# Gain broadcast for the first RMSNorm moved to the tensor engine and PSUM, with the start-up load order and issue order rearranged

A Trainium2 kernel in Tile, reviewed for correctness before it was run.

## The reference

~~~python
import math
import jax, jax.numpy as jnp
from jax import lax
import numpy as np
D_MODEL = 1024
BATCH = 1
SEQ = 1024
DEPTH = 1
CHUNK = 64
Q_BLOCK = 128
POOL_WINDOWS = (2, 4, 8, 16)
N_POOL_GROUPS = len(POOL_WINDOWS)
POOL_GROUP_DIM = D_MODEL // 8
POOL_DIM = N_POOL_GROUPS * POOL_GROUP_DIM
N_HEADS = 8
HEAD_DIM = D_MODEL // 16
V_HEAD_DIM = 2 * HEAD_DIM
QK_DIM = N_HEADS * 2 * HEAD_DIM
V_DIM = N_HEADS * V_HEAD_DIM
IN_DIM = POOL_DIM + 2 * QK_DIM + V_DIM
D_FF = 4 * D_MODEL
N_BRANCHES = 2
EPS = 1e-6
kernel_name = "hybrid_pool_diffattn_gated_encoder"
def rmsnorm(x, g):
    xf = x.astype(jnp.float32)
    y = xf * lax.rsqrt(jnp.mean(xf * xf, axis=-1, keepdims=True) + EPS)
    return (y * g.astype(jnp.float32)).astype(x.dtype)
def head_rmsnorm(x, g):
    xf = x.astype(jnp.float32)
    return xf * lax.rsqrt(jnp.mean(xf * xf, axis=-1, keepdims=True) + EPS) * g.astype(jnp.float32)
def alibi_slopes(n):
    return jnp.asarray(np.array([2.0 ** (-8.0 * (i + 1) / n) for i in range(n)], dtype=np.float32))
def pool_mixer(u, w_grp, scale):
    B, S, _ = u.shape
    uf = u.astype(jnp.float32).reshape(B, S, N_POOL_GROUPS, POOL_GROUP_DIM)
    csum = jnp.pad(jnp.cumsum(uf, axis=1), ((0, 0), (1, 0), (0, 0), (0, 0)))
    t = jnp.arange(S)
    pooled = []
    for g, w in enumerate(POOL_WINDOWS):
        lo = jnp.maximum(t + 1 - w, 0)
        win_sum = csum[:, 1:, g] - csum[:, lo, g]
        cnt = (t + 1 - lo).astype(jnp.float32)
        pooled.append(win_sum / cnt[None, :, None])
    mixed = jnp.stack(pooled, axis=2) - uf
    y = jnp.einsum('bsgc,gcd->bsgd', mixed, w_grp.astype(jnp.float32))
    return (y.reshape(B, S, POOL_DIM) * scale.astype(jnp.float32)).astype(u.dtype)
def diff_attention(q, k, v, g_q, g_k, lam, g_sub, lambda_init):
    B, S = q.shape[0], q.shape[1]
    qn = head_rmsnorm(q, g_q) * (HEAD_DIM ** -0.5)
    kn = head_rmsnorm(k, g_k)
    vf = v.astype(jnp.float32)
    lam = lam.astype(jnp.float32)
    slopes = alibi_slopes(N_HEADS)
    pos = jnp.arange(S)
    key_chunk = pos // CHUNK
    nb = S // Q_BLOCK
    q_blocks = qn.reshape(B, nb, Q_BLOCK, N_HEADS, 2, HEAD_DIM).transpose(1, 0, 2, 3, 4, 5)
    q_pos = pos.reshape(nb, Q_BLOCK)
    neg = jnp.finfo(jnp.float32).min
    def block(args):
        qblk, qp = args
        s = jnp.einsum('bqhid,bkhid->bihqk', qblk, kn)
        dist = jnp.abs(qp[:, None] - pos[None, :]).astype(jnp.float32)
        bias = -slopes[:, None, None] * dist
        allowed = key_chunk[None, :] <= (qp // CHUNK)[:, None]
        s = jnp.where(allowed, s + bias, neg)
        p = jax.nn.softmax(s, axis=-1)
        a = p[:, 0] - lam * p[:, 1]
        return jnp.einsum('bhqk,bkhe->bqhe', a, vf)
    o = lax.map(block, (q_blocks, q_pos))
    o = o.transpose(1, 0, 2, 3, 4).reshape(B, S, N_HEADS, V_HEAD_DIM)
    o = head_rmsnorm(o, g_sub) * (1.0 - lambda_init)
    return o.reshape(B, S, V_DIM).astype(v.dtype)
def setup_inputs(seed: int = 0) -> dict:
    key = jax.random.key(seed)
    ks = jax.random.split(key, 20)
    f32 = jnp.float32
    def nrm(k, shape, fan_in):
        return jax.random.normal(k, shape, f32) * (fan_in ** -0.5)
    def gain(k, shape):
        return 1.0 + 0.05 * jax.random.normal(k, shape, f32)
    return {
        "x": jax.random.normal(ks[0], (BATCH, SEQ, D_MODEL), f32),
        "g_mix": gain(ks[1], (DEPTH, D_MODEL)),
        "w_in": nrm(ks[2], (DEPTH, D_MODEL, IN_DIM), D_MODEL),
        "w_pool_grp": nrm(ks[3], (DEPTH, N_POOL_GROUPS, POOL_GROUP_DIM, POOL_GROUP_DIM), POOL_GROUP_DIM),
        "pool_scale": gain(ks[4], (DEPTH, POOL_DIM)),
        "g_q": gain(ks[5], (DEPTH, HEAD_DIM)),
        "g_k": gain(ks[6], (DEPTH, HEAD_DIM)),
        "lambda_qk": 0.1 * jax.random.normal(ks[7], (DEPTH, 4, HEAD_DIM), f32),
        "g_sub": gain(ks[8], (DEPTH, V_HEAD_DIM)),
        "w_branch_pool": nrm(ks[9], (DEPTH, POOL_DIM, D_MODEL), POOL_DIM),
        "w_branch_attn": nrm(ks[10], (DEPTH, V_DIM, D_MODEL), V_DIM),
        "w_gate": nrm(ks[11], (DEPTH, D_MODEL, N_BRANCHES * D_MODEL), D_MODEL),
        "b_gate": 0.01 * jax.random.normal(ks[12], (DEPTH, N_BRANCHES * D_MODEL), f32),
        "w_out": nrm(ks[13], (DEPTH, D_MODEL, D_MODEL), D_MODEL),
        "g_ffn": gain(ks[14], (DEPTH, D_MODEL)),
        "w_up": nrm(ks[15], (DEPTH, D_MODEL, D_FF), D_MODEL),
        "w_down": nrm(ks[16], (DEPTH, D_FF, D_MODEL), D_FF),
    }
def reference(x, g_mix, w_in, w_pool_grp, pool_scale, g_q, g_k, lambda_qk, g_sub,
              w_branch_pool, w_branch_attn, w_gate, b_gate, w_out, g_ffn, w_up, w_down):
    B, S, _ = x.shape
    for l in range(DEPTH):
        lambda_init = 0.8 - 0.6 * math.exp(-0.3 * l)
        h = rmsnorm(x, g_mix[l])
        z = h @ w_in[l]
        u_pool = z[..., :POOL_DIM]
        q = z[..., POOL_DIM:POOL_DIM + QK_DIM].reshape(B, S, N_HEADS, 2, HEAD_DIM)
        k = z[..., POOL_DIM + QK_DIM:POOL_DIM + 2 * QK_DIM].reshape(B, S, N_HEADS, 2, HEAD_DIM)
        v = z[..., POOL_DIM + 2 * QK_DIM:].reshape(B, S, N_HEADS, V_HEAD_DIM)
        y_pool = pool_mixer(u_pool, w_pool_grp[l], pool_scale[l])
        lq = lambda_qk[l].astype(jnp.float32)
        lam = jnp.exp(jnp.sum(lq[0] * lq[1])) - jnp.exp(jnp.sum(lq[2] * lq[3])) + lambda_init
        y_attn = diff_attention(q, k, v, g_q[l], g_k[l], lam, g_sub[l], lambda_init)
        gates = jax.nn.sigmoid(h @ w_gate[l] + b_gate[l])
        merged = (gates[..., :D_MODEL] * (y_pool @ w_branch_pool[l])
                  + gates[..., D_MODEL:] * (y_attn @ w_branch_attn[l]))
        x = x + merged @ w_out[l]
        h2 = rmsnorm(x, g_ffn[l])
        x = x + jnp.square(jax.nn.relu(h2 @ w_up[l])) @ w_down[l]
    return x
_drawn_inputs = setup_inputs
def setup_inputs(seed=0):
    import zlib
    import numpy as np
    out = dict(_drawn_inputs(seed))
    spreads = {}
    factors = {'pool_scale': 2.671, 'g_q': 2.828, 'g_k': 2.782, 'g_sub': 2.739, 'b_gate': 8.0}
    for name, (base, spread) in spreads.items():
        noise = np.random.default_rng([zlib.crc32(name.encode()), seed]).standard_normal(out[name].shape)
        drawn = base * np.exp(spread * noise) if base else spread * noise
        out[name] = __import__('jax').numpy.asarray(drawn.astype(out[name].dtype))
    for name, factor in factors.items():
        out[name] = (out[name] * factor).astype(out[name].dtype)
    return out
~~~

## The kernel before

This version passed the check below.

Parts that the change does not touch are left out, as marked.

~~~python
from contextlib import ExitStack, contextmanager
import concourse.bass as bass
import concourse.tile as tile
from concourse import mybir
from concourse.masks import make_identity
from concourse._compat import with_exitstack
F32 = mybir.dt.float32
F32R = mybir.dt.float32r
I32 = mybir.dt.int32
AF = mybir.ActivationFunctionType
ALU = mybir.AluOpType
AX = mybir.AxisListType
PSUM = bass.MemoryType.PSUM
DRAM = bass.MemoryType.DRAM
P = 128
S = 1024
D = 1024
NT = S // P
NK = D // P
H = 8
HD = 64
POOLD = 512
WINDOWS = (2, 4, 8, 16)
EPS = 1e-6
MASKED = 1.0e30
BIG = 3.0e38
LAMBDA_INIT = 0.2
N_U, N_W, N_RAW, N_V = 11, 8, 2, 6
N_FW, N_FR, N_FO = 4, 2, 2
N_Q, N_QN = 3, 2
N_Z, N_S, N_T, N_F = 2, 2, 2, 1
N_YU = 5
N_QKVW = 8 * H
N_AHEAD_B, N_AHEAD_A = 5, 3
PREP_AT = (2, 4, 6, 8)
START = "x0 g w2u n0 w0 w1 x1 w3u p s0p s1 x2 s2p s3 x3"
NX = [-2, -1, 0, 0, 0, 1, 2, 3]
LX = [-2, -2, -2, -2, 0, 0, 1, 1]
FU = 170
N_SC = 8
FIRST_ACT = (
    "sq0 w0h w1h w2h T00h w3h w4h T02h T01h w5h w6h T03h w7h "
    "sq1 sq2 zq00 T10h T12h sq3 T11h sq4 V00h T20h lx T13h T22h T21h T23h zq01 V01h T30h T32h"
)
FIRST_DVE = (
    "hn00 hn01 w2l T00l w3l T02l T01l w6l T03l w7l rs1 hn10 hn11 rs2 zr00 gg lp zm00 T10l hn20 hn21 "
    "ls T12l rs3 T11l rs4 V00l qn00 T20l nl T13l T22l hn30 hn31 hn40 hn41 T21l T23l zr01 V01l T30l T32l"
)
FIRST_PE = "z00 tr10"
G_DIST, G_COLS = 1, 2
O = "B1 C2 H6 D3 R7 E4 F5 W-2 A0"
ORDER = [(w[0], int(w[1:])) for w in O.split()]
G_FIRST, G_Z = 9, 10
LATE = 700
N_OP, N_E1, N_E2, N_R1, N_R2 = 8, 11, 6, 4, 3
@with_exitstack
def encoder_kernel(
    ctx: ExitStack,
    tc: tile.TileContext,
    x: bass.AP,
    g_mix: bass.AP,
    w_in: bass.AP,
    w_pool_grp: bass.AP,
# ... lines 64 to 77 left out
):
# ... lines 79 to 83 left out
    const = ctx.enter_context(tc.tile_pool(name="const", bufs=1))
    units = ctx.enter_context(tc.tile_pool(name="units", bufs=1))
    dram = ctx.enter_context(tc.tile_pool(name="dram", bufs=1, space=DRAM))
    mix = ctx.enter_context(ExitStack())
    hp0 = [mix.enter_context(tc.tile_pool(name=f"hp0{i}", bufs=4)) for i in "ab"]
    hp1 = [mix.enter_context(tc.tile_pool(name=f"hp1{i}", bufs=4)) for i in "ab"]
    wpool = mix.enter_context(tc.tile_pool(name="wpool", bufs=1))
    rpool = mix.enter_context(tc.tile_pool(name="rpool", bufs=N_RAW))
    fp = mix.enter_context(tc.tile_pool(name="fp", bufs=1))
    attn = mix.enter_context(ExitStack())
    fq = attn.enter_context(tc.tile_pool(name="fq", bufs=1))
    up = attn.enter_context(tc.tile_pool(name="up", bufs=N_U))
    ps_z = mix.enter_context(tc.tile_pool(name="ps_z", bufs=N_Z, space=PSUM))
    ps_f = mix.enter_context(tc.tile_pool(name="ps_f", bufs=N_F, space=PSUM))
    hcount = [0, 0]
    def htile(shape, dt, name, th):
        hcount[th] += 1
        return (hp1 if th else hp0)[(hcount[th] - 1) // 4 % 2].tile(shape, dt, tag="H", name=name)
    def ut(shape, dt, name):
        return up.tile(shape, dt, tag="U", name=name)
    def raw(shape, name):
        return rpool.tile(shape, F32, tag="raw", name=name)
    def f(ap):
        return ap.bitcast(F32)
    marks = {}
    def split(hi, lo, src, lo_eng=None, key=None):
        a = nc.scalar.copy(hi, src)
        b = (lo_eng or nc.vector).tensor_tensor(lo, src, f(hi), op=ALU.subtract)
        if key:
            marks[key + "h"], marks[key + "l"] = a.ins, b.ins
        return b
    def queue_behind(ins, first):
        tc.add_manual_dep(
            ins, first.name,
            mybir.DependencyInfo(mybir.DependencyClass.NoSync, mybir.DependencyReason.DATA),
            reason="issue order",
        )
    def in_turn(keys):
        keys = keys.split()
        for a, b in zip(keys, keys[1:]):
            queue_behind(marks[b], marks[a])
    def mm3(ps, lhs_hi, lhs_lo, rhs_hi, rhs_lo, first, last, more=False):
        kw = {"skip_group_check": True} if more else {}
        nc.tensor.matmul(ps, lhs_hi, rhs_hi, start=first, stop=False, **kw)
        nc.tensor.matmul(ps, lhs_hi, rhs_lo, start=False, stop=False, **kw)
        return nc.tensor.matmul(ps, lhs_lo, rhs_hi, start=False, stop=last, **kw).ins
    def wt(shape, name):
        return wpool.tile(shape, F32R, tag="W", name=name, bufs=N_W)
    def fw_tile(shape, name):
        return wpool.tile(shape, F32R, tag="fw", name=name, bufs=N_FW)
    def fo_tile(name):
        return fp.tile([P, 576], F32, tag="fo", name=name, bufs=N_FO)
    def fr_tile(shape, name):
        return fp.tile(shape, F32, tag="fr", name=name, bufs=N_FR)
    def fu_tile(name):
        return fq.tile([P, S], F32, tag="fu", name=name)
# ... lines 140 to 170 left out
    def load_split(src, r0, name, tile_fn):
        rw = raw([P, S], f"r{name}")
        loaded[name] = nc.sync.dma_start(rw, src[r0 : r0 + P, :]).ins
        return split_halves(rw, name, tile_fn)
    def y_scaled(d, rbs):
        rw = wpool.tile([P, S], F32, tag="W", name=f"ry{d}", bufs=N_W)
        nc.sync.dma_start(rw, y_dram[d * P : (d + 1) * P, :])
        n = S // len(rbs)
        for i, rb in enumerate(rbs):
            js = slice(i * n, (i + 1) * n)
            nc.sync.dma_start(rb, r_dram[d][js].partition_broadcast(P))
            nc.vector.scalar_tensor_tensor(rw[:, js], rw[:, js], gs, rb, op0=ALU.mult, op1=ALU.mult)
        return rw
    def pair(t):
        return t[:, 0, :], t[:, 1, :]
    def branch_pool(d, ws, ps_fn):
        gs_ = [gate_half(d, th) for th in range(2)]
        for th in range(2):
            ps = proj_T(ps_fn(f"bp{d}_{th}"), ws, lambda k, th: pair(ypT[k][th]), th, nk=4)
            nc.vector.tensor_tensor(mp[d, th], ps, gs_[th], op=ALU.mult)
    identf = units.tile([P, P], F32, name="identf")
    make_identity(nc, identf)
    mhalf = const.tile([P, NT], F32, name="mhalf")
    nc.gpsimd.memset(mhalf, -0.5)
    ones = units.tile([P, P], F32R, name="ones")
    nc.gpsimd.memset(f(ones), 1.0)
    inv = const.tile([P, 16], F32, name="inv")
    for i in range(16):
        nc.gpsimd.memset(inv[:, i : i + 1], 1.0 / (i + 1))
    cols = const.tile([P, 24], F32, name="cols")
    gs = const.tile([P, 1], F32, name="gs")
    zero = const.tile([P, 1], F32, name="zero")
    y_dram = dram.tile([D, S], F32, name="y_dram")
    r_dram = dram.tile([H, S], F32, name="r_dram")
    p_dram = dram.tile([POOLD, S], F32, name="p_dram")
    g_dram = dram.tile([2 * D, S], F32, name="g_dram")
    yd = dram.tile([S, D], F32, name="yd")
    def rsq(dst, ss, n, c):
        first = nc.vector.tensor_scalar(dst, ss, c, EPS, op0=ALU.mult, op1=ALU.add).ins
        nc.gpsimd.tensor_tensor(dst, dst, mhalf[:, :n], op=ALU.pow)
        return first
    def norm_transpose(xt, gb, t, dst, hn, small, banks, halves=False):
        th, c0 = t // 4, (t % 4) * P
        ss = small.tile([P, 1], F32, tag="ss", name=f"ss{t}", bufs=2)
        rs = small.tile([P, 1], F32, tag="rs", name=f"rs{t}", bufs=2)
        if halves:
            s1 = small.tile([P, 1], F32, tag="ss1", name=f"ss1{t}")
            marks[f"sq{t}"] = nc.scalar.activation(hn[:, 0:512], xt[:, 0:512], AF.Square, accum_out=ss).ins
            nc.vector.tensor_tensor_reduce(
                out=hn[:, 512:D], in0=xt[:, 512:D], in1=xt[:, 512:D],
                scale=1.0, scalar=D * EPS, op0=ALU.mult, op1=ALU.add, accum_out=s1,
            )
            nc.vector.tensor_scalar(rs, s1, ss, 1.0 / D, op0=ALU.add, op1=ALU.mult)
            nc.gpsimd.tensor_tensor(rs, rs, mhalf[:, 0:1], op=ALU.pow)
        else:
            marks[f"sq{t}"] = nc.scalar.activation(hn, xt, AF.Square, accum_out=ss).ins
            marks[f"rs{t}"] = rsq(rs, ss, 1, 1.0 / D)
        for j in range(2):
            js = slice(j * 512, (j + 1) * 512)
            marks[f"hn{t}{j}"] = nc.vector.scalar_tensor_tensor(
                hn[:, js], xt[:, js], rs, gb[:, js], op0=ALU.mult, op1=ALU.mult
            ).ins
            trp, trtag = banks[j % len(banks)]
            ps = trp.tile([P, 512], F32, tag=trtag, name=f"hps{t}_{j}")
            for i in range(4):
                k = 4 * j + i
                marks[f"tr{t}{k}"] = nc.tensor.transpose(
                    ps[:, i * P : (i + 1) * P], hn[:, k * P : (k + 1) * P], identf
                ).ins
            for i in range(2):
                kp = 2 * j + i
                src = ps[:, i * 256 : (i + 1) * 256].rearrange("p (a b) -> p a b", a=2)
                split(
                    dst[kp, th, 0][:, :, c0 : c0 + P], dst[kp, th, 1][:, :, c0 : c0 + P], src, key=f"T{t}{kp}"
                )
    def alloc_T(tile_fn, prefix, th):
        return {
            (kp, th, hl): tile_fn([P, 2, 512], F32R, f"{prefix}{kp}_{th}_{hl}", th)
            for kp in range(NK // 2)
            for hl in range(2)
        }
    with ExitStack() as ph:
        sq_pool = ph.enter_context(tc.tile_pool(name="sq", bufs=1))
        sp = ph.enter_context(tc.tile_pool(name="sp", bufs=1))
        ps_s = ph.enter_context(tc.tile_pool(name="ps_s", bufs=N_S, space=PSUM))
        ps_o = ph.enter_context(tc.tile_pool(name="ps_o", bufs=1, space=PSUM))
        ps_t = ph.enter_context(tc.tile_pool(name="ps_t", bufs=N_T, space=PSUM))
        def s1(shape, dt, name, tag, bufs=1):
            return sq_pool.tile(shape, dt, tag=tag, name=name, bufs=bufs)
        xs = {}
        def utf(shape, name):
            return ut(shape, F32, name)
        def kv_tiles(h):
            K = [ut([P, 2, 512], F32R, f"K{h}_{i}") for i in range(2)]
            V = [ut([P, 4, 2, P], F32R, f"V{h}_{i}") for i in range(2)]
            KV[h] = (K, V)
        def load_x(t):
            xs[t] = ut([P, D], F32, f"x{t}")
            for c in range(0, D, 512 if t == 0 else D):
                e = c + 512 if t == 0 else D
                nc.sync.dma_start(xs[t][:, c:e], x[t * P : (t + 1) * P, c:e])
        w_qkv = w_in[:, POOLD:].rearrange("(kk p) (s c) -> p kk s c", p=P, s=3)
        Wh = {}
        raws = {}
        def load_w(h, kp, raw_fn=raw):
            rw = raw_fn([P, 2, 384], f"rqkv{h}_{kp}")
            for i in range(2):
                marks[f"lw{h}{2 * kp + i}"] = (nc.scalar if h == 0 and kp == 2 else nc.sync).dma_start(
                    rw[:, i, :].rearrange("p (s c) -> p s c", s=3),
                    w_qkv[:, 2 * kp + i, :, h * P : (h + 1) * P],
                ).ins
            raws[h, kp] = rw
        def norm_x(t):
            if t % 4 == 0:
                hT.update(alloc_T(htile, "hT", t // 4))
            if FU >> t & 1:
                hn = fu_tile(f"hn{t}")
            else:
                hn = ut([P, D], F32, f"hn{t}")
            banks = [(ps_t, "tr"), (ps_s, "sc")][: 2 if t < N_SC else 1]
            norm_transpose(xs.pop(t), gmb, t, hT, hn, sp, banks, t == 0)
        def split_w(h, kp, eng):
            rw = raws.pop((h, kp))
            for i in range(2):
                w = wt([P, 2, 384], f"wqkv{h}_{2 * kp + i}")
                split(w[:, 0, :], w[:, 1, :], rw[:, i, :], eng, "" if h else f"w{2 * kp + i}")
                Wh.setdefault(h, []).append(w)
        KV = {}
        hT = {}
        for w in START.split():
            if w[0] == "x":
                load_x(int(w[1]))
            elif w[0] == "n":
                norm_x(int(w[1]))
            elif w[0] == "w":
                load_w(0, int(w[1]), utf if w[2:] else raw)
            elif w[0] == "s":
                split_w(0, int(w[1]), nc.gpsimd if w[2:] else nc.vector)
            elif w[0] == "p":
                gqk = sp.tile([P, 2, HD], F32, name="gqk")
                nc.sync.dma_start(gqk[:, 0, :], g_q[0].partition_broadcast(P))
                nc.sync.dma_start(gqk[:, 1, :], g_k[0].partition_broadcast(P))
                lqk = s1([P, 4, HD], F32, "lqk", "oq")
                nc.sync.dma_start(lqk, lambda_qk[0].partition_broadcast(P))
            elif w[0] == "g":
                gmb = ut([P, D], F32, "gmb")
                nc.scalar.dma_start(gmb, g_mix[0].partition_broadcast(P))
        rows = sp.tile([32, P], F32, name="rows")
        nc.gpsimd.memset(rows, 0.0)
        nc.sync.dma_start(rows[0:16, :], b_gate[0].rearrange("(r p) -> r p", p=P))
        nc.sync.dma_start(rows[16:20, :], pool_scale[0].rearrange("(r p) -> r p", p=P))
        nc.sync.dma_start(rows[20:21, :], g_sub)
        dist = s1([P, S], F32, "dist", "dist")
        def distances():
            di = ut([P, S], I32, "di")
            nc.gpsimd.iota(di, pattern=[[-1, S]], base=S - P, channel_multiplier=1)
            nc.scalar.activation(dist, di, AF.Abs)
            nc.gpsimd.memset(dist[0:64, S - 64 : S], MASKED)
        def columns():
            cols_ps = ps_t.tile([P, 512], F32, tag="tr", name="cols_ps")
            nc.tensor.transpose(cols_ps[:, 0:32], rows, identf[0:32, 0:32])
            nc.vector.tensor_copy(cols, cols_ps[:, 0:24])
            nc.vector.tensor_scalar(gs, cols[:, 20:21], 1.0 - LAMBDA_INIT, None, op0=ALU.mult)
        def small_params():
            marks["gg"] = nc.vector.scalar_tensor_tensor(
                gg, gqk[:, 0, :], HD ** -0.5, gqk[:, 1, :], op0=ALU.mult, op1=ALU.mult
            ).ins
            marks["lp"] = nc.vector.tensor_tensor(lp, lqk[:, 0:4:2, :], lqk[:, 1:4:2, :], op=ALU.mult).ins
            marks["ls"] = nc.vector.tensor_reduce(ls, lp, axis=AX.X, op=ALU.add).ins
            marks["lx"] = nc.scalar.activation(ls, ls, AF.Exp).ins
            marks["nl"] = nc.vector.scalar_tensor_tensor(
                nlam, ls[:, 1:2], -LAMBDA_INIT, ls[:, 0:1], op0=ALU.add, op1=ALU.subtract
            ).ins
        gg = sp.tile([P, HD], F32, name="gg")
        lp = sp.tile([P, 2, HD], F32, name="lp")
        ls = sp.tile([P, 2], F32, name="ls")
        nlam = sp.tile([P, 1], F32, name="nlam")
# ... lines 348 to 350 left out
        SS = {}
        gghs = {}
        def head_start(h):
            gghs[h] = sp.tile([P, HD], F32, tag="ggh", name=f"ggh{h}", bufs=2)
            nc.gpsimd.tensor_scalar(gghs[h], gg, -(2.0 ** (h + 1)), None, op0=ALU.mult)
            kv_tiles(h)
            Zs[h] = sp.tile([P, 2, NT], F32, tag="Z", name=f"Z{h}", bufs=2)
            SS[h] = sp.tile([P, NT], F32, tag="SS", name=f"SS{h}", bufs=2)
        def stage_qkv(h, t):
            th, c0 = t // 4, (t % 4) * P
            z = ps_z.tile([P, 512], F32, tag="z", name=f"z{h}_{t}")
            st[h, t] = {"z": z}
            for k in range(NK):
                l_hi = hT[k // 2, th, 0][:, k % 2, c0 : c0 + P]
                l_lo = hT[k // 2, th, 1][:, k % 2, c0 : c0 + P]
                w = Wh[h][k]
                marks[f"z{h}{t}"] = mm3(z[:, 0:384], l_hi, l_lo, w[:, 0, :], w[:, 1, :], k == 0, k == NK - 1)
                yield
        def stage_prep(h, t):
            th = t // 4
            V, ggh = KV[h][1], gghs[h]
            z = st[h, t]["z"]
            sq = s1([P, 256], F32, f"sq{h}_{t}", "sq")
            ms = sp.tile([P, 4], F32, tag="ms", name=f"ms{h}_{t}", bufs=3)
            key = f"{h}{t}"
            marks["zq" + key] = nc.scalar.activation(sq, z[:, 0:256], AF.Square).ins
            marks["zr" + key] = nc.vector.tensor_reduce(
                ms, sq.rearrange("p (a b) -> p a b", a=4), axis=AX.X, op=ALU.add
            ).ins
            marks["zm" + key] = rsq(ms, ms, 4, 1.0 / HD)
            split(V[th][:, t % 4, 0, :], V[th][:, t % 4, 1, :], z[:, 256:384], key="V" + key)
            qn = s1([P, 2, 2, HD], F32, f"qn{h}_{t}", "qn", N_QN)
            marks["qn" + key] = nc.vector.tensor_tensor(
                qn.rearrange("p m a b -> p a m b"),
                z[:, 0:256].rearrange("p (a m b) -> p a m b", a=2, m=2),
                ms.rearrange("p (a m) -> p a m", a=2).unsqueeze(3).broadcast_to([P, 2, 2, HD]),
                op=ALU.mult,
            ).ins
            nc.gpsimd.tensor_tensor(
                qn[:, :, 1, :], qn[:, :, 1, :], ggh.unsqueeze(1).broadcast_to([P, 2, HD]), op=ALU.mult
            )
            st[h, t] = {"qn": qn}
            yield
        def stage_qkT(h, t):
            th, c0 = t // 4, (t % 4) * P
            K, qn = KV[h][0][th], st[h, t]["qn"]
            tr = ps_t.tile([P, 512], F32, tag="tr", name=f"tk{h}_{t}")
            for m in range(2):
                nc.tensor.transpose(
                    tr[:, m * P : (m + 1) * P], qn[:, m, :, :].rearrange("p a b -> p (a b)"), identf
                )
            Q = s1([P, 2, 2, P], F32R, f"Q{h}_{t}", "Q", N_Q)
            q, k = (tr[a * HD : (a + 1) * HD, 0 : 2 * P].rearrange("p (m c) -> p m c", m=2) for a in range(2))
            at_q, at_k = slice(0, HD), slice(HD, P)
            k_hi, q_hi = K[at_k, :, c0 : c0 + P], Q[at_q, :, 1, :]
            nc.scalar.copy(k_hi, k)
            nc.vector.tensor_tensor(K[at_q, :, c0 : c0 + P], k, f(k_hi), op=ALU.subtract)
            nc.scalar.copy(q_hi, q)
            nc.vector.tensor_tensor(Q[at_k, :, 1, :], q, f(q_hi), op=ALU.subtract)
            nc.vector.tensor_tensor(Q[at_q, :, 0, :], q, f(q_hi), op=ALU.subtract)
            nc.scalar.copy(Q[at_k, :, 0, :], q)
            st[h, t]["Q"] = Q
            yield
        def stage_scores(h, t):
            K, Q = KV[h][0], st[h, t]["Q"]
# ... lines 416 to 421 left out
            nm = sp.tile([P, 2, 2], F32, tag="nm", name=f"nm{h}_{t}", bufs=3)
            Z = Zs[h]
            o0 = S - P - P * t
            for i in range(2):
                last = None
                for c in range(0, n, 512):
                    w = min(512, n - c)
                    sc = ps_s.tile([P, 512], F32, tag="sc", name=f"sc{h}_{t}_{i}_{c}")
                    rhs = K[c // 512][:, i, 0:w]
                    dst = sc[:, 0:w]
                    if w == P:
                        rhs = rhs.unsqueeze(1).broadcast_to([P, 2, P])
                        dst = sc[:, 0 : 2 * P].rearrange("p (a b) -> p a b", a=2)
                    nc.tensor.matmul(dst, Q[:, i, 0, :], rhs, start=True, stop=False)
                    nc.tensor.matmul(dst, Q[:, i, 1, :], rhs, start=False, stop=True)
                    acc = nm[:, i, c // 512 : c // 512 + 1]
                    nc.vector.tensor_tensor_reduce(
# ... lines 439 to 450 left out
            cf = sp.tile([P, 1], F32, tag="cf", name=f"cf{h}_{t}", bufs=3)
            nc.vector.reciprocal(cf, Z[:, 1, t : t + 1])
            nc.vector.scalar_tensor_tensor(cf, cf, Z[:, 0, t : t + 1], nlam, op0=ALU.mult, op1=ALU.mult)
            nc.vector.scalar_tensor_tensor(
                s[0][:, 0:n], s[1][:, 0:n], cf, s[0][:, 0:n], op0=ALU.mult, op1=ALU.add
            )
            if (h, t) == (H - 1, NT - 1):
                nc.vector.tensor_scalar(zero, Z[:, 1, t : t + 1], 0.0, None, op0=ALU.mult)
            st[h, t]["a"] = s[0]
            yield
        def new_AT(h, p):
            ATs[h, p] = [ut([P, 2, 2, 256], F32R, f"AT{h}_{p}_{j}") for j in range(p + 1)]
        def stage_aT(h, t):
# ... lines 464 to 468 left out
            for j in range((t + 4) // 4):
                nb = min(4, t + 1 - 4 * j)
                ta = ps_t.tile([P, 512], F32, tag="tr", name=f"ta{h}_{t}_{j}")
                for i in range(nb):
                    nc.tensor.transpose(
                        ta[:, i * P : (i + 1) * P], a[:, (4 * j + i) * P : (4 * j + i + 1) * P], identf
                    )
# ... lines 476 to 483 left out
        def stage_pv(h, p):
            V, rooms = KV[h][1], ATs.pop((h, p))
            po = ps_o.tile([P, 512], F32, tag="o", name=f"po{h}_{p}")
            both = po.rearrange("p (d c) -> p d c", d=2)
            nkt = 2 * p + 2
            order = [*range(nkt - 2), nkt - 1, nkt - 2] if p else [0, 1]
            for i, kt in enumerate(order):
                v_hi, v_lo = (V[kt // 4][:, kt % 4, d, :] for d in range(2))
                a = rooms[kt // 2][:, :, kt % 2, :]
                if kt < nkt - 1:
                    nc.tensor.matmul(both, v_hi, a, start=i == 0, stop=False)
                    nc.tensor.matmul(po[:, 0:256], v_lo, a[:, 0, :], start=False, stop=i == nkt - 1)
                else:
                    for v in (v_hi, v_lo):
                        nc.tensor.matmul(both[:, :, P:256], v, a[:, :, P:256], start=False, stop=i == nkt - 1 and v is v_lo)
                if i % 2 and i < nkt - 1:
                    yield
            oS = s1([P, 256], F32, f"oS{h}_{p}", "oS", 2)
            oq = s1([P, 256], F32, f"oq{h}_{p}", "oq")
            nc.scalar.copy(oS, po[:, 256:512])
            nc.vector.tensor_tensor(oS, po[:, 0:256], oS, op=ALU.add)
            nc.scalar.activation(oq, oS, AF.Square)
            nc.scalar.dma_start(y_dram[h * P : (h + 1) * P, p * 256 : (p + 1) * 256], oS)
            oqs = s1([P, 2, 256], F32R, f"oqs{h}_{p}", "oqs")
            split(oqs[:, 0, :], oqs[:, 1, :], oq)
            st[h, p, "o"] = (po, oq, oqs)
            yield
        def stage_ssq(h, p):
            po, oq, oqs = st.pop((h, p, "o"))
            nc.tensor.matmul(po[:, 256:512], ones, oqs[:, 0, :], start=True, stop=False)
            nc.tensor.matmul(po[:, 256:512], ones, oqs[:, 1, :], start=False, stop=True)
            for i in range(2):
                nc.vector.tensor_tensor_reduce(
                    out=oq[:, i * P : (i + 1) * P], in0=po[:, 256 + i * P : 256 + (i + 1) * P], in1=identf,
                    scale=1.0, scalar=0.0, op0=ALU.mult, op1=ALU.add,
                    accum_out=SS[h][:, 2 * p + i : 2 * p + i + 1],
                )
            yield
        def stage_norm(h):
            rz = sp.tile([P, NT], F32, tag="rz", name=f"rz{h}")
            r = sp.tile([P, NT], F32, tag="r", name=f"r{h}")
            nc.vector.reciprocal(rz, Zs[h][:, 0, :])
            nc.vector.tensor_tensor(r, SS[h], rz, op=ALU.mult)
            nc.vector.tensor_tensor(r, r, rz, op=ALU.mult)
            nc.vector.tensor_scalar(r, r, 1.0 / P, EPS, op0=ALU.mult, op1=ALU.add)
            nc.gpsimd.tensor_tensor(r, r, mhalf, op=ALU.pow)
            nc.gpsimd.tensor_tensor(r, r, rz, op=ALU.mult)
            tr = ps_t.tile([P, 512], F32, tag="tr", name=f"trr{h}")
            nc.tensor.transpose(tr[0:NT, 0:P], r, identf)
            rT = sp.tile([NT, P], F32, tag="rT", name=f"rT{h}")
            nc.scalar.copy(rT, tr[0:NT, 0:P])
            nc.scalar.dma_start(r_dram[h].rearrange("(t q) -> t q", q=P), rT)
            yield
        small_params()
        N = H * NT
        def stage(w, g):
# ... lines 540 to 550 left out
            elif w == "E":
                yield from stage_aT(h, t)
            elif w == "F" and t % 2:
                yield from stage_pv(h, t // 2)
            elif w == "H" and t % 2:
                yield from stage_ssq(h, t // 2)
            elif w == "R" and t == NT - 1:
                yield from stage_norm(h)
            elif w == "W" and t == 0 and h:
                for kp in range(NK // 2):
                    load_w(h, kp)
                    split_w(h, kp, nc.gpsimd)
        for g in range(-2, N + 8):
            for t in range(4, NT):
# ... lines 565 to 574 left out
            for tok in ORDER:
# ... lines 576 to 578 left out
                here = tc.cur_priority
                if tok[0] in "HR" and i == N - 1:
                    tc.cur_priority += LATE
                next(gens[tok], None)
# ... lines 583 to 589 left out
    def fill_w(src, c0, name):
        ws = []
        for j in range(2):
# ... lines 593 to 596 left out
            w = fw_tile([P, 2, 4, P], f"fw{name}_{j}")
            stored["lo"] = split(w[:, 0], w[:, 1], rw, nc.gpsimd).ins
            ws.append(w)
        return ws
    nb = [0]
    def spare_bank(name):
        nb[0] += 1
        pool, tag = (ps_f, "f") if nb[0] % 3 == 0 else (ps_z, "z")
        return pool.tile([P, 512], F32, tag=tag, name=name)
    def fill_bank(name):
        return ps_f.tile([P, 512], F32, tag="f", name=name)
    def fill_proj(ws, th, name, bank_fn=fill_bank):
        ps = bank_fn(name)
        for k in range(NK):
            w = ws[k // 4]
            mm3(
                ps, w[:, 0, k % 4, :], w[:, 1, k % 4, :],
                hT[k // 2, th, 0][:, k % 2, :], hT[k // 2, th, 1][:, k % 2, :], k == 0, k == NK - 1,
            )
        return ps
    def pool_group(g):
        win = WINDOWS[g]
        ws = fill_w(w_in, g * P, f"pool{g}")
        rg = fr_tile([P, P], f"rgrp{g}")
        nc.sync.dma_start(rg, w_pool_grp[g])
        wg = fq.tile([P, 2, P], F32R, tag="wg", name=f"wgrp{g}")
        split(wg[:, 0, :], wg[:, 1, :], rg, nc.gpsimd)
        u = fu_tile(f"u{g}")
        for th in range(2):
            ps = fill_proj(ws, th, f"u{g}_{th}")
            nc.scalar.copy(u[:, th * 512 : (th + 1) * 512], ps)
            n0 = 16 * th
            src = u[:, 512 * th - n0 : 512 * (th + 1)]
            n = 512 + n0
            cur, sh = src, 1
            while sh < win:
# ... lines 633 to 638 left out
            if th == 0:
                e = win - 1
                nc.vector.tensor_tensor(cur[:, 0:e], cur[:, 0:e], inv[:, 0:e], op=ALU.mult)
                nc.vector.tensor_tensor(cur[:, 0:e], cur[:, 0:e], src[:, 0:e], op=ALU.subtract)
            e += n0
            nc.vector.scalar_tensor_tensor(
                cur[:, e:n], cur[:, e:n], 1.0 / win, src[:, e:n], op0=ALU.mult, op1=ALU.subtract
            )
            m = fq.tile([P, 2, 512], F32R, tag="mx", name=f"mix{g}_{th}")
            split(m[:, 0, :], m[:, 1, :], cur[:, n0:n])
            yield
            ps = ps_f.tile([P, 512], F32, tag="f", name=f"yp{g}_{th}")
# ... lines 651 to 670 left out
    wa_dram = dram.tile([28, P, 2, 512], F32, name="wa_dram")
    ORDER_BA = [(j, kk) for j in "1267543" for kk in range(4)]
    def weight_unit(src, digits, kk, ch):
        cs = slice(ch * 256, (ch + 1) * 256)
        q = fq.tile([P, 4, 256], F32, tag="mx", name=f"wq{kk}_{ch}")
# ... lines 676 to 722 left out
    vpool = attn.enter_context(tc.tile_pool(name="vpool", bufs=1))
    pb = mix.enter_context(tc.tile_pool(name="pb", bufs=5, space=PSUM))
    nbank = [0, 0]
    def bank(name):
        nbank[0] += 1
        i = nbank[0] % 8
        if 1 <= i <= 3:
            return (ps_f if i == 3 else ps_z).tile([P, 512], F32, tag="f" if i == 3 else "z", name=name)
        return pb.tile([P, 512], F32, tag="b", name=name)
# ... lines 732 to 743 left out
    def row_factors(d):
        return [fq.tile([P, S], F32, tag=("fu", "mx")[d % 2], name=f"rb{d}")]
# ... lines 746 to 764 left out
    def h_slab(name):
        return hp0[1].tile([P, 2, 512], F32, tag="H", name=name)
# ... lines 767 to 797 left out
    def split_b(n):
# ... lines 799 to 801 left out
        yb_ba[n] = yb = vpool.tile([P, 2, 512], F32R, tag="B", name=f"yb{n}", bufs=6)
        split(yb[:, 0, :], yb[:, 1, :], b)
        if j == "2":
            first_sums(kk)
            second_sums(kk)
    def ba_step(banks, n):
        j, kk = ORDER_BA[n]
        wa, yb = wa_ba.pop(n), yb_ba.pop(n)
# ... lines 810 to 819 left out
    def merged(d, th, c):
        mT[d, th] = t = (hp1[1 - d // 4] if th else hp0[d // 4]).tile([P, 2, 512], F32R, tag="H", name=f"mT{d}_{th}")
        split(t[:, 0, :], t[:, 1, :], c)
    for i, (a_, th) in enumerate(((0, 0), (2, 0), (4, 1), (6, 1), (4, 0), (6, 0), (0, 1), (2, 1))):
        t = hp1[i // 4].tile([P, 2, 512], F32, tag="H", name=f"mp{a_}_{th}")
# ... lines 825 to 844 left out
    kept_ba = {}
    def copies(name, banks, tiles):
        kept_ba[name] = slabs(tiles)
        for c, ps in zip(kept_ba[name], banks):
            nc.scalar.copy(c, ps)
    def plus(name, banks):
        for c, ps in zip(kept_ba[name], banks):
            nc.vector.tensor_tensor(c, ps, c, op=ALU.add)
# ... lines 853 to 885 left out
    def pool_of(stack, name, bufs, space=None, side=None):
        kw = {} if space is None else {"space": space}
        return stack.enter_context(
            tc.tile_pool(name=name, bufs=bufs, reuse_waits="tile", side=side, **kw)
# ... lines 890 to 897 left out
    edge = ctx.enter_context(tc.tile_pool(name="edge", bufs=1, side="right"))
    nc.gpsimd.memset(edge.tile([P, 120], F32, name="edge"), 0.0)
# ... lines 900 to 904 left out
    Bq = {
        q: tuple(nb_pool.tile([P, 4, 512], F32R, tag="h", name=f"B{q}{i}") for i in "hl")
        for q in ("11", "21")
    }
    gfb = nt.tile([P, D], F32, name="gfb")
# ... lines 910 to 912 left out
    def out_proj(ws, t, dh):
        th, c0 = t // 4, (t % 4) * P
        cs = slice(dh * 512, (dh + 1) * 512)
        if t not in y:
            y[t] = py.tile([P, D], F32, tag="y", name=f"y{t}")
        nc.sync.dma_start(y[t][:, cs], x[t * P : (t + 1) * P, cs])
        if th:
            ps = pb.tile([P, 512], F32, tag="b", name=f"op{t}_{dh}")
# ... lines 921 to 930 left out
    def w_room(shape, name):
        return wpool.tile(shape, F32R, tag="W", name=name, bufs=N_W)
    def h_room(shape, name):
        return hp0[1].tile(shape, F32R, tag="H", name=name)
# ... lines 935 to 943 left out
    def norm_token(t, bank_fn):
        ss = const.tile([P, 2], F32, tag="nss", name=f"nss{t}", bufs=2)
        rs = const.tile([P, 1], F32, tag="nrs", name=f"nrs{t}", bufs=2)
# ... lines 947 to 969 left out
    nd = dram.tile([2, 4, P, 4, P], F32, name="nd")
# ... lines 971 to 1005 left out
    def ev(name, shape=(P, 512)):
        return e1.tile(list(shape), F32, tag="ev", name=name)
    for q in ("T2", "T1", "T3", "22", "T4"):
        Bq[q] = tuple(hpT[q].tile([P, 4, 512], F32R, tag="h", name=f"B{q}{i}") for i in "hl")
    kept_b = {}
    T1s = {}
    def second_half(t, between=None):
# ... lines 1013 to 1016 left out
        b12, b22 = norm_token(t, lambda j, name: bm.tile([P, 512], F32, tag="ZWY"[j], name=name))
# ... lines 1018 to 1048 left out
    NP = w_up.shape[1] // 256
    U_NAMES = ("11", "12", "22", "S1", "S2", "S3", "S4")
    ud = {
        (n, q): dram.tile([P, 2, 512], F32, name=f"ud{n}_{q}") for n in U_NAMES for q in range(NP // 2)
    }
    SIDES = {
# ... lines 1055 to 1057 left out
    ADDS = "673"
# ... lines 1059 to 1065 left out
    def a_op(p, name, src, eng):
        a = (pw1 if name == "11" else pw).tile([P, 2, 4, P], F32R, tag="op", name=f"A{name}_{p}")
        last[f"A{name}_{p}"] = split(a[:, 0], a[:, 1], src, eng).ins
        return a
    def up_pair(p):
        cols_p = w_up[:, p * 2 * P : (p + 1) * 2 * P].rearrange("(kk p) (i c) -> i p kk c", p=P, i=2)
        def load(i, pool_):
            r = pool_.tile([P, NK, P], F32, tag="rw", name=f"wu{p}_{i}")
            nc.sync.dma_start(r, cols_p[i])
            return {f"{i + 1}{j + 1}": r[:, 4 * j : 4 * j + 4, :] for j in range(2)}
        A = load(0, pr1)
        X = bx.tile([P, 512], F32, tag="X", name=f"X{p}", bufs=4)
        Y = (bm if p % 2 else bx).tile([P, 512], F32, tag="Y", name=f"Y{p}")
# ... lines 1079 to 1082 left out
        C = {}
# ... lines 1084 to 1096 left out
        S1, S2, S3, S4 = (
            (e2 if p % 3 or i > 2 else es).tile([P, 4, P], F32, tag="sm", name=f"s{i}_{p}")
# ... lines 1099 to 1106 left out
        Z = zp.tile([P, 512], F32, tag=zt, name=f"Z{p}", bufs=zb)
# ... lines 1108 to 1117 left out
        W = bm.tile([P, 512], F32, tag="W", name=f"W{p}")
# ... lines 1119 to 1142 left out
    AHEAD = 4
# ... lines 1144 to 1197 left out
    NQ = NP // 2
    T1s, T2s = {}, {}
    def kept(tag, q):
        return pd.tile([P, 2, 512], F32, tag=tag, name=f"{tag}_{q}", bufs=NQ)
    def keep(name):
        return pd.tile([P, 512], F32, tag="kp", name=name, bufs=12)
    def quarter(j, q, ab, dh):
        nraw[1] += j not in "1t"
        first = q % 4 < 2 if j == "1" else j != "t" and nraw[1] % 3 == 0
        r = prws[0 if first else 1].tile([P, 2, 512], F32, tag="rw", name=f"wd{j}_{q}_{ab}{dh}")
# ... lines 1208 to 1236 left out
    def operands(j, q):
        nraw[0] += 1
        ur = purs[nraw[0] > 2 and nraw[0] % 2].tile([P, 2, 512], F32, tag="ur", name=f"ur{j}_{q}")
        nc.sync.dma_start(ur, ud[SIDES[j][0], q])
        out_ = []
        for n, src, pool_ in (("u", ur, puo), ("w", second(j, q), pwo)):
            hi, lo = (pool_.tile([P, 2, 512], F32R, tag="op", name=f"{n}{j}_{q}{x}") for x in "hl")
# ... lines 1244 to 1246 left out
    ends = NQ - 1, NQ - 3
    def d_step(banks, j, q, ops, ts):
        uh, ul, wh, wl = ops
        for i in range(2):
# ... lines 1251 to 1261 left out
    def last_step(ps, j, q, ops, half):
        uh, ul, wh, wl = ops
        c, cs = slice(3 * P, 4 * P), slice(half * 256, half * 256 + 256)
        for i in range(2):
# ... lines 1266 to 1268 left out
            )
    def d_product(banks, j, final=None, early={}):
        for q in range(NQ - 2 if final else NQ):
            d_step(banks, j, q, early.get(q) or operands_behind(j, q), range(4))
# ... lines 1273 to 1285 left out
    def residual(name, t, dh):
        r = pd.tile([P, 512], F32, tag="yr", name=f"{name}{t}{dh}", bufs=3)
        nc.sync.dma_start(r, yd[t * P : (t + 1) * P, dh * 512 : (dh + 1) * 512])
        return r
    def with_residual(banks, name, th, dh):
        got = []
        for t in range(4):
# ... lines 1293 to 1295 left out
        return got
    def finish_out(banks, parts, th, dh, rest=None):
        for t in range(4):
            add(dve, parts[t], banks[t], parts[t])
# ... lines 1300 to 1307 left out
    def four(tag):
        return [bd.tile([P, 512], F32, tag=tag, name=f"D{tag}{t}", bufs=4) for t in range(4)]
# ... lines 1310 to 1317 left out
    DX = four("a")
    d_product(DX, "1", early=early)
    x1 = with_residual(DX, "x1y", 0, 0)
    DY = four("b")
# ... lines 1322 to 1325 left out
    DZ = four("b")
# ... lines 1327 to 1333 left out
    DV = four("a")
    rest = bd.tile([P, 512], F32, tag="b", name="Drest", bufs=4)
    d_product(DV, "4", rest)
    finish_out(DV, U3, 1, 0, rest)
_INS = [
# ... lines 1339 to 1341 left out
_OUTS = [((1, 1024, 1024), "float32")]
def kernel(**inputs):
# ... lines 1344 to 1350 left out
    for name in _INS:
        a = _np.ascontiguousarray(inputs[name])
        arrays[f"in_{name}_dram"] = a
        args.append(nc.dram_tensor(f"in_{name}_dram", a.shape, _mybir.dt.from_np(a.dtype), kind="ExternalInput").ap())
    for i, (shape, dtype) in enumerate(_OUTS):
        dt = _mybir.dt.from_np(_np.dtype(dtype))
        args.append(nc.dram_tensor(f"out_{i}_dram", shape, dt, kind="ExternalOutput").ap())
# ... lines 1358 to 1363 left out
~~~

## The change

The change replaces the 128-partition broadcast DMA of `g_mix` with a one-row load and two K=1 matmuls against `ones`, which spread the gain over all partitions in two PSUM banks. The first `N_GP` = 2 tokens take the gain straight from PSUM. ScalarE copies the banks into `gmb` a little later, in the gaps after `sq1` and `sq2`, for the remaining tokens. The start-up loads are reordered to use the DMA time this frees, and all head-0 weight loads now go through the sync queue.

~~~diff
--- before.py
+++ after.py
@@ -32,16 +32,17 @@
 N_YU = 5
 N_QKVW = 8 * H
 N_AHEAD_B, N_AHEAD_A = 5, 3
 PREP_AT = (2, 4, 6, 8)
-START = "x0 g w2u n0 w0 w1 x1 w3u p s0p s1 x2 s2p s3 x3"
+START = "x0 g n0 w0 w1 w2u w3u x1 s0p s1 x2 s2p s3 x3 p"
 NX = [-2, -1, 0, 0, 0, 1, 2, 3]
 LX = [-2, -2, -2, -2, 0, 0, 1, 1]
 FU = 170
 N_SC = 8
+N_GP = 2
 FIRST_ACT = (
     "sq0 w0h w1h w2h T00h w3h w4h T02h T01h w5h w6h T03h w7h "
-    "sq1 sq2 zq00 T10h T12h sq3 T11h sq4 V00h T20h lx T13h T22h T21h T23h zq01 V01h T30h T32h"
+    "sq1 gc0 sq2 gc1 zq00 T10h T12h sq3 T11h sq4 V00h T20h lx T13h T22h T21h T23h zq01 V01h T30h T32h"
 )
 FIRST_DVE = (
     "hn00 hn01 w2l T00l w3l T02l T01l w6l T03l w7l rs1 hn10 hn11 rs2 zr00 gg lp zm00 T10l hn20 hn21 "
     "ls T12l rs3 T11l rs4 V00l qn00 T20l nl T13l T22l hn30 hn31 hn40 hn41 T21l T23l zr01 V01l T30l T32l"
@@ -227,9 +228,9 @@
             marks[f"rs{t}"] = rsq(rs, ss, 1, 1.0 / D)
         for j in range(2):
             js = slice(j * 512, (j + 1) * 512)
             marks[f"hn{t}{j}"] = nc.vector.scalar_tensor_tensor(
-                hn[:, js], xt[:, js], rs, gb[:, js], op0=ALU.mult, op1=ALU.mult
+                hn[:, js], xt[:, js], rs, gb[j], op0=ALU.mult, op1=ALU.mult
             ).ins
             trp, trtag = banks[j % len(banks)]
             ps = trp.tile([P, 512], F32, tag=trtag, name=f"hps{t}_{j}")
             for i in range(4):
@@ -274,9 +275,9 @@
         raws = {}
         def load_w(h, kp, raw_fn=raw):
             rw = raw_fn([P, 2, 384], f"rqkv{h}_{kp}")
             for i in range(2):
-                marks[f"lw{h}{2 * kp + i}"] = (nc.scalar if h == 0 and kp == 2 else nc.sync).dma_start(
+                marks[f"lw{h}{2 * kp + i}"] = nc.sync.dma_start(
                     rw[:, i, :].rearrange("p (s c) -> p s c", s=3),
                     w_qkv[:, 2 * kp + i, :, h * P : (h + 1) * P],
                 ).ins
             raws[h, kp] = rw
@@ -287,9 +288,10 @@
                 hn = fu_tile(f"hn{t}")
             else:
                 hn = ut([P, D], F32, f"hn{t}")
             banks = [(ps_t, "tr"), (ps_s, "sc")][: 2 if t < N_SC else 1]
-            norm_transpose(xs.pop(t), gmb, t, hT, hn, sp, banks, t == 0)
+            gb = g_ps if t < N_GP else [gmb[:, 0:512], gmb[:, 512:D]]
+            norm_transpose(xs.pop(t), gb, t, hT, hn, sp, banks, t == 0)
         def split_w(h, kp, eng):
             rw = raws.pop((h, kp))
             for i in range(2):
                 w = wt([P, 2, 384], f"wqkv{h}_{2 * kp + i}")
@@ -313,9 +315,15 @@
                 lqk = s1([P, 4, HD], F32, "lqk", "oq")
                 nc.sync.dma_start(lqk, lambda_qk[0].partition_broadcast(P))
             elif w[0] == "g":
                 gmb = ut([P, D], F32, "gmb")
-                nc.scalar.dma_start(gmb, g_mix[0].partition_broadcast(P))
+                g_row = fu_tile("g_row")
+                nc.scalar.dma_start(g_row[0:1, :], g_mix)
+                banks = (ps_o, "o"), (ps_f, "f")
+                g_ps = [pool.tile([P, 512], F32, tag=tag, name=f"g_ps{tag}") for pool, tag in banks]
+                for j, ps in enumerate(g_ps):
+                    nc.tensor.matmul(ps, f(ones)[0:1, :], g_row[0:1, j * 512 : (j + 1) * 512], start=True, stop=True)
+                    marks[f"gc{j}"] = nc.scalar.copy(gmb[:, j * 512 : (j + 1) * 512], ps).ins
         rows = sp.tile([32, P], F32, name="rows")
         nc.gpsimd.memset(rows, 0.0)
         nc.sync.dma_start(rows[0:16, :], b_gate[0].rearrange("(r p) -> r p", p=P))
         nc.sync.dma_start(rows[16:20, :], pool_scale[0].rearrange("(r p) -> r p", p=P))
~~~

## The check

The check is the build for the chip, then a run in the instruction-level simulator with its race detector on. The run must end, and the outputs must be finite and agree with the reference within bounds. The ways it can end:

A. it passes
B. a data race: two accesses to the same memory (SBUF, PSUM or DRAM) that nothing orders, a PSUM bank conflict among them
C. a semaphore race: a wait that different increments can meet, or an increment or clear that is not ordered with a wait and can change what the wait sees
D. deadlock or hang: instructions wait on each other for ever, whether the build finds the cycle, the simulator stops, or the run times out
E. NaN or inf turns up in an output or on the way
F. wrong values: finite, but they differ from the reference by more than the check allows
G. a read of memory that was never written or still holds another tile's data, or an access out of bounds
H. the build refuses the kernel: no space, an operand or instruction that the hardware rules do not allow, or a check of the builder such as low-precision accumulation
I. the chip stops the program with an error

## The review, before the run

**Least trusted place: `gmb` and its copies `gc0`, `gc1`.** `gmb = ut([P, D], F32, "gmb")` has tag "U" in `up`. Its first write used to be a DMA that waited for nothing. It is now `nc.scalar.copy(gmb[:, 0:512], ps)`, marked `gc0`, and `FIRST_ACT` places that mark late: "... w7h sq1 gc0 sq2 gc1 zq00".

Tile hands out slots of one tag at the first write, in the code's order of first writes. With the new `START`, that order for tag "U" is:
- `x0` (DMA)
- `gmb` (`gc0`)
- `hn0` (`sq0`; bit 0 of `FU` = 170 is clear, so `hn0` is a "U" tile)
- `rqkv0_2` and `rqkv0_3`
- `x1`, `x2`, `x3`

That is 8 tiles for `N_U` = 11 slots, so space is not the problem. The order is.
- `sq0` is the first write of `hn0` and must come after `gc0`. `in_turn` puts `gc0` behind `sq1`, which is behind `sq0` through the ACT chain. This is a cycle.
- The load of `x1` must come after `gc0`. `sq1` reads `x1`, and `gc0` is behind `sq1`. This is a second cycle.
- `rqkv0_2` and `rqkv0_3` must also follow `gc0`, yet their splits `w4h` to `w7h` stand before `sq1` in the ACT chain.

The old order shows no such inversion. T02h does precede T01h, but those tiles live in different pools (`hp0b` and `hp0a`). `w0h` to `w7h` run in code order. The "U" writes `sq2`, `sq4`, `V00h` also run in code order.

**The PSUM banks of `g_ps`.** `gc0` is traced before `hn00`, and both read the bank of `ps_o`, on ScalarE and VectorE. The Trainium skill's PSUM page says two engines reading one bank and quadrant at once collide, reads against reads included. Tile serialises same-bank pairs within a tensor. If it does so in traced order, `hn00` waits for `gc0`. `gc0` waits for `sq1`, which stands behind `T00h`, and `T00h` needs the transposes of `hn00`. That is a third cycle. If read pairs were not ordered, `gc0` and `hn10` could overlap, since both become ready shortly after `sq1`. That would be a bank conflict instead.

**Checked and found safe.**
- `g_row` takes the single "fu" slot before `hn1`. It is released after the two matmuls, which wait for neither `sq1` nor any norm.
- `ps_o` and `ps_f` have one buffer each. Their next users, `stage_pv` and the fill work, come later and wait for the readers.
- Each matmul writes [128, 512] fp32, exactly one bank, with `start=True, stop=True`. No accumulation state is inherited.
- Only row 0 of `g_row` is read, and the DMA writes it in full. `f(ones)[0:1, :]` is set by the memset. There is no unwritten read.
- `g_mix` is [1, 1024] and matches `g_row[0:1, :]`.
- Multiplying by 1.0 with K=1 in fp32 leaves the gain's value as it was.
- `scalar_tensor_tensor` now has one SBUF tensor and one PSUM tensor. The skill's PSUM page allows one PSUM tensor input on VectorE.
- `gb[j]` selects the right half in both forms, and `t < N_GP` covers tokens 0 and 1.
- `hn20` needs `gc0` and `hn21` needs `gc1`, and `gc1` stands before `zq00`, so that order alone would be satisfiable.
- Moving the `kp == 2` loads to `nc.sync` changes only the queue. Tile supplies the semaphores.
- `p` at the end of `START` still precedes `small_params()`.

**Conclusion.** Backward issue edges are not wrong in themselves: `T00h` behind `w2h` was one before the change. Here the backward edge sits on a first write, in a tag whose later first writes feed the instruction being waited for. The scheduler has no instruction it can place, and the build should report a deadlock.

Chances: A 14%, B 5%, C 1%, D 74%, E 1%, F 1%, G 1%, H 2%, I 1%.

Forecast: D

## The result

The version deadlocked.

~~~text
DeadlockException: Deadlock detected!
Tile rqkv1_0_824 (needed by I-825, InstDMACopy from kernel.py::279) is waiting for a slot of tag 'raw' of pool 'rpool' (bufs=2); all of that tag's slots are held by rqkv0_0_193, rqkv0_1_196.
Tile wq0_1_6857 (needed by I-6858, InstDMACopy from kernel.py::686) is waiting for a slot of tag 'mx' of pool 'fq' (bufs=1); all of that tag's slots are held by wq0_0_6762.
Tile frgate3_0_6981 (needed by I-6982, InstDMACopy from kernel.py::602) is waiting for a slot of tag 'fr' of pool 'fp' (bufs=2); all of that tag's slots are held by frgate2_0_6886, frgate2_1_6891.
Tile fwgate2_0_6888 (needed by I-6889, InstTensorCopy from kernel.py::111) is waiting for a slot of tag 'fw' of pool 'wpool' (bufs=4); all of that tag's slots are held by fwgate0_0_6698, fwgate0_1_6703, fwgate1_0_6793, fwgate1_1_6798.
If the tiles on a line above must be live at the same time, raise bufs= for their tag or give some of them another tag.
  line 1366, in kernel: with _tile.TileContext(nc, schedule_with_timeline_sim=True) as tc:
~~~

## The repair

A later version passed the same check. Against the failing version:

~~~diff
--- before.py
+++ after.py
@@ -32,22 +32,22 @@
 N_YU = 5
 N_QKVW = 8 * H
 N_AHEAD_B, N_AHEAD_A = 5, 3
 PREP_AT = (2, 4, 6, 8)
 START = "x0 g n0 w0 w1 w2u w3u x1 s0p s1 x2 s2p s3 x3 p"
 NX = [-2, -1, 0, 0, 0, 1, 2, 3]
 LX = [-2, -2, -2, -2, 0, 0, 1, 1]
 FU = 170
 N_SC = 8
-N_GP = 2
+N_GP = 1
 FIRST_ACT = (
     "sq0 w0h w1h w2h T00h w3h w4h T02h T01h w5h w6h T03h w7h "
-    "sq1 gc0 sq2 gc1 zq00 T10h T12h sq3 T11h sq4 V00h T20h lx T13h T22h T21h T23h zq01 V01h T30h T32h"
+    "sq1 sq2 zq00 T10h T12h sq3 T11h sq4 V00h T20h lx T13h T22h T21h T23h zq01 V01h T30h T32h"
 )
 FIRST_DVE = (
     "hn00 hn01 w2l T00l w3l T02l T01l w6l T03l w7l rs1 hn10 hn11 rs2 zr00 gg lp zm00 T10l hn20 hn21 "
     "ls T12l rs3 T11l rs4 V00l qn00 T20l nl T13l T22l hn30 hn31 hn40 hn41 T21l T23l zr01 V01l T30l T32l"
 )
 FIRST_PE = "z00 tr10"
 G_DIST, G_COLS = 1, 2
 O = "B1 C2 H6 D3 R7 E4 F5 W-2 A0"
 ORDER = [(w[0], int(w[1:])) for w in O.split()]
@@ -252,30 +252,30 @@
         }
     with ExitStack() as ph:
         sq_pool = ph.enter_context(tc.tile_pool(name="sq", bufs=1))
         sp = ph.enter_context(tc.tile_pool(name="sp", bufs=1))
         ps_s = ph.enter_context(tc.tile_pool(name="ps_s", bufs=N_S, space=PSUM))
         ps_o = ph.enter_context(tc.tile_pool(name="ps_o", bufs=1, space=PSUM))
         ps_t = ph.enter_context(tc.tile_pool(name="ps_t", bufs=N_T, space=PSUM))
         def s1(shape, dt, name, tag, bufs=1):
             return sq_pool.tile(shape, dt, tag=tag, name=name, bufs=bufs)
-        xs = {}
+        xs, x_loads = {}, []
         def utf(shape, name):
             return ut(shape, F32, name)
         def kv_tiles(h):
             K = [ut([P, 2, 512], F32R, f"K{h}_{i}") for i in range(2)]
             V = [ut([P, 4, 2, P], F32R, f"V{h}_{i}") for i in range(2)]
             KV[h] = (K, V)
         def load_x(t):
             xs[t] = ut([P, D], F32, f"x{t}")
             for c in range(0, D, 512 if t == 0 else D):
                 e = c + 512 if t == 0 else D
-                nc.sync.dma_start(xs[t][:, c:e], x[t * P : (t + 1) * P, c:e])
+                x_loads.append(nc.sync.dma_start(xs[t][:, c:e], x[t * P : (t + 1) * P, c:e]).ins)
         w_qkv = w_in[:, POOLD:].rearrange("(kk p) (s c) -> p kk s c", p=P, s=3)
         Wh = {}
         raws = {}
         def load_w(h, kp, raw_fn=raw):
             rw = raw_fn([P, 2, 384], f"rqkv{h}_{kp}")
             for i in range(2):
                 marks[f"lw{h}{2 * kp + i}"] = nc.sync.dma_start(
                     rw[:, i, :].rearrange("p (s c) -> p s c", s=3),
                     w_qkv[:, 2 * kp + i, :, h * P : (h + 1) * P],
@@ -304,22 +304,25 @@
                 load_x(int(w[1]))
             elif w[0] == "n":
                 norm_x(int(w[1]))
             elif w[0] == "w":
                 load_w(0, int(w[1]), utf if w[2:] else raw)
             elif w[0] == "s":
                 split_w(0, int(w[1]), nc.gpsimd if w[2:] else nc.vector)
             elif w[0] == "p":
                 gqk = sp.tile([P, 2, HD], F32, name="gqk")
-                nc.sync.dma_start(gqk[:, 0, :], g_q[0].partition_broadcast(P))
-                nc.sync.dma_start(gqk[:, 1, :], g_k[0].partition_broadcast(P))
+                with tc.issue_after(x_loads[-1]):
+                    nc.sync.dma_start(gqk[:, 0, :], g_q[0].partition_broadcast(P))
+                with tc.issue_after(x_loads[-1]):
+                    nc.sync.dma_start(gqk[:, 1, :], g_k[0].partition_broadcast(P))
                 lqk = s1([P, 4, HD], F32, "lqk", "oq")
-                nc.sync.dma_start(lqk, lambda_qk[0].partition_broadcast(P))
+                with tc.issue_after(x_loads[-1]):
+                    nc.sync.dma_start(lqk, lambda_qk[0].partition_broadcast(P))
             elif w[0] == "g":
                 gmb = ut([P, D], F32, "gmb")
                 g_row = fu_tile("g_row")
                 nc.scalar.dma_start(g_row[0:1, :], g_mix)
                 banks = (ps_o, "o"), (ps_f, "f")
                 g_ps = [pool.tile([P, 512], F32, tag=tag, name=f"g_ps{tag}") for pool, tag in banks]
                 for j, ps in enumerate(g_ps):
                     nc.tensor.matmul(ps, f(ones)[0:1, :], g_row[0:1, j * 512 : (j + 1) * 512], start=True, stop=True)
                     marks[f"gc{j}"] = nc.scalar.copy(gmb[:, j * 512 : (j + 1) * 512], ps).ins
~~~

## Which parts matter

Each of these was run through the same check:

- only the part of the repair at lines 41 to 44 (from `N_GP = 2`) of the failing version: passed the check
- only the part of the repair at lines 261 to 261 (from `xs = {}`) of the failing version: deadlocked, as before

## Why

**The fault.** The change puts two marks into `FIRST_ACT`: "sq1 gc0 sq2 gc1 zq00". `gc0` is the copy `nc.scalar.copy(gmb[:, j * 512 : (j + 1) * 512], ps)` for j = 0, and it is now the first write of `gmb`. Before the change, a DMA with nothing to wait for made that write.

`gmb` has tag "U", and tiles of one tag get their slots in the order in which the code first writes them. From `START`, that order is `x0`, `gmb` (`gc0`), `hn0` (`sq0`), `rqkv0_2`, `rqkv0_3`, `x1`, `x2`, `x3`. `hn0` belongs here because bit 0 of `FU` = 170 is clear.

**The cycle.** In code, `gc0` stands before `sq0`. Slot order makes `sq0` wait for `gc0`. The chain runs "sq0 w0h w1h ... w7h sq1 gc0", so `gc0` waits for `sq0`. A second loop has the same shape: the load of `x1` must follow `gc0`, `sq1` reads `x1`, and `gc0` is behind `sq1`.

**How the message follows.**
- `rqkv0_0` and `rqkv0_1` come first in code, loaded by `w0` and `w1` of `START`. Their readers `w0h` to `w3h` sit behind `sq0`, so neither tile is released. `rqkv1_0`, loaded later in code for head 1, then finds both `raw` slots held.
- No line names tag 'U'. The eight tiles of `START` fit in 11 slots, so the wait there is over order, not room.
- `fwgate0` and `fwgate1` come before `fwgate2_0` and hold all four `fw` slots. Their readers are projections over `hT`, which the blocked norms never fill.
- The reader of `frgate2_0` is the split into `fwgate2_0`, so it holds its slot too, and the later `frgate3_0` waits.
- `wq0_0` precedes `wq0_1`. Its readers are left out above, so that line cannot be traced.

The `fw` and `fr` lines are consequences. That `rqkv0_0` is still held fits a stop at or before `w1h`, which points to `sq0`. A stop only at `T00h` would have let `w0h` and `w1h` run.

**The repair.** The part at lines 41 to 44 passes alone. It sets `N_GP = 1` and takes `gc0` and `gc1` out of `FIRST_ACT`. With the marks gone, `gc0` needs only its matmul, so `gmb` can take its slot before `sq0`. This is a cure: the circular order no longer exists.

That part holds two edits, and no run separates them. By the code, removing the marks is what breaks the cycle, and as far as these two loops go `N_GP = 2` could stay (not run). `N_GP = 1` with the marks kept would leave both loops (not run). Going from 2 to 1, `N_GP` changes where token 1 reads the gain.

The line `xs, x_loads = {}, []` alone deadlocks as before. The `x_loads.append` and `tc.issue_after(x_loads[-1])` lines only queue the parameter loads behind the last x load of `START`. The first part passes without them, so they have nothing to do with the fault.

**Not settled.** The message does not print the edge on which `sq0` waits, and the call that applies `FIRST_ACT` is left out above. Nor does the message show whether `gc0` and `hn00`, two readers of one PSUM bank, are ordered against each other. If they are, that closes a further loop, which the same removal opens.

## On a chip

No program was produced, so nothing could reach a chip: the exception is raised while `TileContext` schedules the kernel. The cycle lies between the order of slot assignment and the requested issue order. This rests on the tool message and the code; nothing shown says what the same issue order with hand-assigned addresses would do.

## The review in hindsight

The forecast was right, and the part run agrees with the cause named.

The deciding step was to ask where `gmb` now gets its first write: "Its first write used to be a DMA that waited for nothing." The review then listed the first writes of tag "U" in code order and laid them beside `FIRST_ACT`. That gave "`sq0` is the first write of `hn0` and must come after `gc0`", against a chain that puts `gc0` behind `sq1`.

It also counted "8 tiles for `N_U` = 11 slots" and set lack of room aside. The message agrees, since no 'U' line appears in it.

The loop through the PSUM bank of `g_ps` was offered only on a condition. The message does not need it: `rqkv0_0` is still held, which fits a stop before `T00h`. That loop was neither confirmed nor refuted, and the forecast did not rest on it.

## What to carry to other kernels

When the first write of a tile moves from a free DMA to a compute instruction, list the first writes of its tag in code order and compare that list with every hand-made issue chain. A chain that places one of those writes behind an instruction needing a later tile of the same tag is a deadlock, even with slots to spare. The tags in a deadlock message may be only the consequences: look for the earliest holder in code order and ask why its readers never ran.
